# A change to a kernel

A Trainium2 kernel in raw Bass. Each change is traced through the code before it is run; then its result is given, and at the end why.

## The inputs

From the reference program:

~~~python
D_MODEL = 1024
BATCH = 1
SEQ = 512
DEPTH = 1
MEM_LEN = 256
EPS = 1e-6
POOL_WINDOWS = (2, 4, 8, 16)
POOL_GROUPS = len(POOL_WINDOWS)
POOL_GROUP_DIM = D_MODEL // 8
POOL_WIDTH = POOL_GROUPS * POOL_GROUP_DIM
MAX_WINDOW = max(POOL_WINDOWS)
SWA_HEAD_DIM = 64
SWA_HEADS = D_MODEL // SWA_HEAD_DIM
SWA_KV_HEADS = 2
SWA_GROUP = SWA_HEADS // SWA_KV_HEADS
SWA_WIDTH = SWA_HEADS * SWA_HEAD_DIM
SWA_KV_WIDTH = SWA_KV_HEADS * SWA_HEAD_DIM
WINDOW = 128
BLOCK = 128
ROPE_THETA = 10000.0
MEM_HEADS = 4
MEM_HEAD_DIM = D_MODEL // 8
MEM_WIDTH = MEM_HEADS * MEM_HEAD_DIM
N_BRANCHES = 3
IN_WIDTH = POOL_WIDTH + SWA_WIDTH + 2 * SWA_KV_WIDTH + MEM_WIDTH + N_BRANCHES * D_MODEL
PEER_HEADS = 8
N_KEYS = 128
N_EXPERTS = N_KEYS * N_KEYS
PEER_KEY_DIM = 256
PEER_HALF = PEER_KEY_DIM // 2
PEER_TOPK = 16
PEER_CHUNK = 128
NEG_INF = -1e30
kernel_name = "hybrid_pool_swa_mem_peer_block"
_drawn_inputs = setup_inputs
def setup_inputs(seed: int = 0) -> dict:
    key = jax.random.key(seed)
    ks = jax.random.split(key, 24)
    L, D = DEPTH, D_MODEL
    nrm = jax.random.normal
    x = nrm(ks[0], (BATCH, SEQ, D), jnp.float32)
    mem = nrm(ks[1], (BATCH, MEM_LEN, D), jnp.float32)
    positions = (jnp.arange(SEQ, dtype=jnp.int32)[None, :]
                 + jax.random.randint(ks[2], (BATCH, 1), 0, 1024, dtype=jnp.int32))
    return {
        "x": x,
        "mem": mem,
        "positions": positions,
        "norm1_g": 1.0 + 0.05 * nrm(ks[3], (L, D), jnp.float32),
        "mem_norm_g": 1.0 + 0.05 * nrm(ks[4], (L, D), jnp.float32),
        "w_in": nrm(ks[5], (L, D, IN_WIDTH), jnp.float32) * D ** -0.5,
        "w_pool": nrm(ks[6], (L, POOL_GROUPS, POOL_GROUP_DIM, POOL_GROUP_DIM), jnp.float32) * POOL_GROUP_DIM ** -0.5,
        "pool_scale": 1.0 + 0.1 * nrm(ks[7], (L, POOL_WIDTH), jnp.float32),
        "attn_sinks": 0.5 * nrm(ks[8], (L, SWA_HEADS), jnp.float32),
        "w_mem_kv": nrm(ks[9], (L, D, 2 * MEM_WIDTH), jnp.float32) * D ** -0.5,
        "w_branch_pool": nrm(ks[10], (L, POOL_WIDTH, D), jnp.float32) * POOL_WIDTH ** -0.5,
        "w_branch_swa": nrm(ks[11], (L, SWA_WIDTH, D), jnp.float32) * SWA_WIDTH ** -0.5,
        "w_branch_mem": nrm(ks[12], (L, MEM_WIDTH, D), jnp.float32) * MEM_WIDTH ** -0.5,
        "w_out": nrm(ks[13], (L, D, D), jnp.float32) * D ** -0.5,
        "norm2_g": 1.0 + 0.05 * nrm(ks[14], (L, D), jnp.float32),
        "peer_w_q": nrm(ks[15], (L, D, PEER_HEADS * PEER_KEY_DIM), jnp.float32) * D ** -0.5,
        "peer_sub_keys": nrm(ks[16], (L, PEER_HEADS, 2, N_KEYS, PEER_HALF), jnp.float32) * PEER_HALF ** -0.5,
        "peer_u": nrm(ks[17], (L, N_EXPERTS, D), jnp.float32) * D ** -0.5,
        "peer_v": nrm(ks[18], (L, N_EXPERTS, D), jnp.float32) * 0.5,
        "final_norm_g": 1.0 + 0.05 * nrm(ks[19], (D,), jnp.float32),
    }
def setup_inputs(seed=0):
    import zlib
    import numpy as np
    out = dict(_drawn_inputs(seed))
    spreads = {}
    factors = {'mem_norm_g': 3.722, 'attn_sinks': 8.0}
    for name, (base, spread) in spreads.items():
        noise = np.random.default_rng([zlib.crc32(name.encode()), seed]).standard_normal(out[name].shape)
        drawn = base * np.exp(spread * noise) if base else spread * noise
        out[name] = __import__('jax').numpy.asarray(drawn.astype(out[name].dtype))
    for name, factor in factors.items():
        out[name] = (out[name] * factor).astype(out[name].dtype)
    return out
~~~

## The kernel

This version passes the check below. Parts that the changes do not touch are left out, as marked.

~~~python
import math
from contextlib import ExitStack
import concourse.bass as bass
import numpy as np
from concourse import mybir
T, D, P = 512, 1024, 128
TT, KC = T // P, D // P
M = 256
MT = M // P
TD = T - P
DENSE = slice(P, T)
HEAD, WINDOW = 64, 128
POOL_WINDOWS = (2, 4, 8, 16)
PAD = max(POOL_WINDOWS)
PEER_H, TOPK, NKEYS = 8, 16, 128
HK = PEER_H * TOPK
NEXP = NKEYS * NKEYS
NI = NEXP // P
NEG = -1e30
BELOW = -3.0e38
EPS = 1e-6
# ... lines 22 to 27 stand in the diff
S_EV = S_U + NI
CHUNKS = S_EV + NI
RAW = 4
Q_ORDER = [q // 2 + 4 * (q % 2) for q in range(8)]
R_KM, R_K, R_V, R_POOL, R_Q, R_QM, R_PQ, R_U = 0, 4, 5, 6, 10, 18, 22, 38
I_PLAIN, I_GATES = 60, 48
I_SPREAD = 2
# ... lines 35 to 65 left out
def build(nc, dram, out):
    f32, f32r, f16, u32, i32 = (mybir.dt.float32, mybir.dt.float32r, mybir.dt.float16,
                                mybir.dt.uint32, mybir.dt.int32)
    ACT, ALU, AX = mybir.ActivationFunctionType, mybir.AluOpType, mybir.AxisListType
    with ExitStack() as ctx:
# ... lines 71 to 94 left out
        ident = keep("ident", [P])
        gains = keep("gains", [3, KC])
        pscale = keep("pscale", [4])
        sinks = keep("sinks", [16])
# ... lines 99 to 105 left out
        mx = keep("mx", [8])
        mcap = keep("mcap", [8])
        negm = keep("negm", [8])
        sdiff = keep("sdiff", [8])
        sexp = keep("sexp", [8])
        rsum = keep("rsum", [8])
        den = keep("den", [8])
        rinv = keep("rinv", [8])
# ... lines 114 to 127 left out
        mask = a("mask", [2, 2 * WINDOW])
        kdup = a("kdup", [2, WINDOW + T])
        v_sb = a("v_sb", [2, TT, HEAD])
# ... lines 131 to 134 left out
        qr = a("qr", [2, T])
# ... lines 136 to 138 left out
        probT = a("probT", [2, T])
        g = Place(y.at)
        mg_hi = g("mg_hi", [KC, T], f32r)
        mg_lo = g("mg_lo", [KC, T], f32r)
        sg = g("sg", [3, T])
        part = g("part", [3, T])
# ... lines 145 to 152 left out
        prob = (prob0, prob1)
# ... lines 154 to 197 left out
        both01 = ctx.enter_context(nc.psum_tensor("both01", [P, 1024], f32))
        bank = [both01[:, 0:512], both01[:, 512:1024]]
# ... lines 200 to 205 left out
        hi_ready, lo_ready, chunk_used = sem("hi_ready"), sem("lo_ready"), sem("chunk_used")
        value_lo_ready = sem("value_lo_ready")
        proj_read = sem("proj_read")
# ... lines 209 to 219 left out
        swapped, rotated = sem("swapped"), sem("rotated")
        k_ready, v_ready, v_turned = sem("k_ready"), sem("v_ready"), sem("v_turned")
        pooled, mixed = sem("pooled"), sem("mixed")
        y_hi, y_lo = sem("y_hi"), sem("y_lo")
        scored, score_read, capped = sem("scored"), sem("score_read"), sem("capped")
        expd, prob_ready = sem("expd"), sem("prob_ready")
        probT_done, probT_read = sem("probT_done"), sem("probT_read")
        attended = sem("attended")
        gated, branch_read = sem("gated"), sem("branch_read")
        merged, merged_hi, merged_lo = sem("merged"), sem("merged_hi"), sem("merged_lo")
# ... lines 230 to 374 left out
        def _(pool):
            step = Steps(pool, pool_step)
            step(pool.memset(ident[:, :], 0.0))
            pool.affine_select(out=ident[:, :], in_=ident[:, :], compare_op=ALU.not_equal, fill=1.0,
                               base=0, pattern=[[-1, P]], channel_multiplier=1).then_inc(consts, 1)
            step(pool.memset(mask[:, :, :], 0.0))
            for f in range(2):
                step(pool.affine_select(out=mask[:, f, :], in_=mask[:, f, :], compare_op=ALU.is_ge, fill=NEG,
                                        base=WINDOW, pattern=[[-1, 2 * WINDOW]], channel_multiplier=1))
                step(pool.affine_select(out=mask[:, f, :], in_=mask[:, f, :], compare_op=ALU.is_ge, fill=NEG,
                                        base=-1, pattern=[[1, 2 * WINDOW]], channel_multiplier=-1))
            step(pool.affine_select(out=mask[:, 0, :], in_=mask[:, 0, :], compare_op=ALU.is_ge, fill=NEG,
                                    base=-WINDOW, pattern=[[1, 2 * WINDOW]], channel_multiplier=0))
# ... lines 388 to 393 left out
            def low(n, k, pieces=1):
                pool.wait_ge(hi_ready, n + 1)
                for at in range(0, D, D // pieces):
                    cols = slice(at, at + D // pieces)
# ... lines 398 to 425 left out
        def _(pe):
            passes = ((w_hi, 0), (w_hi, 1), (w_lo, 0))
            def chunk(n):
                pe.wait_ge(lo_ready, n + 1)
            def product(dst, slot, rhs, k0=0, k1=KC, r0=0, used=True, before=None):
                for k in range(k0, k1):
                    if before is not None:
                        before(k)
                    for wi, (w, low) in enumerate(passes):
                        last = pe.matmul(dst, w[:, slot, k * P:(k + 1) * P], rhs[low][:, r0 + k - k0, :],
                                         start=(k == k0 and wi == 0), stop=(k == k1 - 1 and wi == 2))
                if used:
                    last.then_inc(chunk_used, 1)
                return last
            def dense_product(dst, n, slot):
# ... lines 441 to 449 left out
                last.then_inc(chunk_used, 1)
            hT = (hT_hi, hT_lo)
            memT = (memT_hi, memT_lo)
            yT = (yT_hi, yT_lo)
            def project(n, rn, rhs, cols=T, strict=False, before=None):
                chunk(n)
                if strict:
                    pe.wait_ge(proj_read, rn)
                elif rn >= 2:
                    pe.wait_ge(proj_read, rn - 1)
                product(bank[0 if strict else rn % 2][:, 0:cols], n % 2, rhs, before=before)
            def turn(src, tok_ready, base, k, first=False):
                if k >= 4 or not first:
                    pe.wait_ge(turned_lo, base + max(k - 3, 0))
# ... lines 464 to 469 left out
            def split_ready(base):
                return lambda k: pe.wait_ge(turned_lo, base + k + 1)
# ... lines 472 to 483 left out
            for q in range(4):
# ... lines 485 to 492 left out
                last.then_inc(chunk_used, 1)
# ... lines 494 to 497 left out
            def turn_values():
                pe.wait_ge(proj_read, R_V + 1)
                for t in range(TT):
                    last = pe.transpose(bank[5][:, t * P:(t + 1) * P], vT[:, t * P:(t + 1) * P], ident[:, :])
                last.then_inc(v_turned, 1)
            def mix(gi):
                pe.wait_ge(pooled, gi + 1)
                if gi >= 2:
                    pe.wait_ge(y_lo, gi - 1)
                pe.matmul(bank[6 + gi % 2][:, :], wpool[:, gi, :], ub[:, PAD:], start=True,
                          stop=True).then_inc(mixed, 1)
            for gi in range(4):
                project(S_POOL + gi, R_POOL + gi, hT)
                if gi == 0:
                    turn_values()
                else:
                    mix(gi - 1)
# ... lines 515 to 545 stand in the diff
                    for n in (2 * j, 2 * j + 1):
                        for half in range(2):
# ... lines 548 to 553 stand in the diff
                    for n in (2 * j, 2 * j + 1):
                        for half in range(2):
                            last = pe.matmul(bank[1][:, n * P:(n + 1) * P], vm[:, half, u * P:(u + 1) * P],
                                             probT[:, j, (n % 2 * 2 + half) * P:(n % 2 * 2 + half + 1) * P],
                                             start=(half == 0), stop=(half == 1))
                last.then_inc(attended, 1)
            pe.wait_ge(vm_read, 1)
            pe.wait_ge(v_ready, 1)
            pe.wait_ge(k_ready, 1)
            for u in range(8):
                kv = u % 2
                pe.wait_ge(rotated, 1 + u + 1)
                if u >= 1:
                    pe.wait_ge(score_read, 4 * u)
                for n in range(TT):
                    for h in range(2):
                        last = pe.matmul(bank[2 + 2 * h + n // 2][:, n % 2 * 2 * WINDOW:(n % 2 + 1) * 2 * WINDOW],
                                         qr[h * HEAD:(h + 1) * HEAD, u % 2, n * P:(n + 1) * P],
                                         kdup[h * HEAD:(h + 1) * HEAD, kv, n * P:n * P + 2 * WINDOW],
                                         start=True, stop=True)
                        if n % 2:
                            last.then_inc(scored, 1)
# ... lines 576 to 583 stand in the diff
                for n in range(TT):
                    last = pe.matmul(mem_scores(u, n), qr[:, u % 2, n * P:(n + 1) * P], kmT[:, u, :],
# ... lines 586 to 615 stand in the diff
                        before(t)
                    for w, low_l in ((w_hi, 0), (w_lo, 0), (w_hi, 1)):
                        for half in range(2):
                            last = pe.matmul(bank[2 * t + half][:, :], lhs[low_l][:, t * P:(t + 1) * P],
                                             w[:, slot, half * 512:(half + 1) * 512],
                                             start=first and low_l == 0 and w is w_hi, stop=final and low_l == 1)
                    if final and t < TT - 1:
# ... lines 623 to 637 stand in the diff
            def next_turn(k):
                if k + 4 < KC:
                    turn(x2n, MT + TT + 1, 2 * KC, k + 4)
                pe.wait_ge(turned_lo, 2 * KC + k + 1)
            def queries(c0, dc, before=None):
                rn = R_PQ + dc
                chunk(c0 + (S_PQ + dc))
                pe.wait_ge(proj_read, c0 + (rn - 1))
                product(bank[rn % 2][:, :], (S_PQ + dc) % 2, hT, before=before)
            def sub_scores(c0, dc):
                b = dc % 2
                pe.wait_ge(proj_read, c0 + (R_PQ + dc + 1))
                pe.wait_ge(sub_read, c0 + (dc + 1))
# ... lines 651 to 662 left out
            def experts(i0, di):
                n, rn = S_U + di, R_U + di
                pe.wait_ge(proj_read, rn - 1 + i0)
# ... lines 666 to 695 left out
            def weigh(i0, di, first=False, final=False):
# ... lines 697 to 705 left out
                for t in range(1, TT):
                    if first and t == TT - 1:
                        pe.wait_ge(proj_read, R_U + NI)
# ... lines 709 to 723 left out
                last.then_inc(chunk_used, 1)
# ... lines 725 to 732 left out
        def _(act):
# ... lines 734 to 736 left out
            def split(base, loop=0):
                slot = base % RAW
                act.wait_ge(raw_loaded[slot], loop * (16 // RAW) + (base // RAW + 1) * 16)
                if base >= 2:
                    act.wait_ge(chunk_used, loop + (base - 1))
                act.activation(w_hi[:, base % 2, :], raw[:, slot, :], ACT.Copy).then_inc(hi_ready, 1)
# ... lines 743 to 748 left out
            act.activation(std[:, 0:MT], ssum[:, 0:MT], ACT.Sqrt, scale=1.0 / D,
                           bias=eps[:, :]).then_inc(std_ready, 1)
# ... lines 751 to 753 left out
            for k in range(KC):
                act.wait_ge(turned, k + 1)
                act.activation(memT_hi[:, k, :], bank[k][:, 0:M], ACT.Copy,
                               scale=gains[:, 1, k:k + 1]).then_inc(turned_hi, 1)
            def deviation(dst, src, t, col):
                step(act.activation(dst[:, t, :], src[:, t, :], ACT.Square, accum_out=ssum[:, col:col + 1]))
                act.activation(std[:, col:col + 1], ssum[:, col:col + 1], ACT.Sqrt, scale=1.0 / D,
                               bias=eps[:, :]).then_inc(std_ready, 1)
            def turn_high(gain, base, k):
                act.wait_ge(turned, base + k + 1)
                act.activation(hT_hi[:, k, :], bank[4 + k % 4][:, :], ACT.Copy,
                               scale=gains[:, gain, k:k + 1]).then_inc(turned_hi, 1)
# ... lines 766 to 768 left out
            for h in range(4):
# ... lines 770 to 772 left out
                act.wait_ge(chunk_used, S_KM + h + 1)
                split(S_KM + h + 2)
                act.activation(kmT[:, h, :], bank[(R_KM + h) % 2][:, 0:M], ACT.Copy).then_inc(proj_read, 1)
# ... lines 776 to 786 left out
            act.activation(sinT[:, :], sinT[:, :], ACT.Sin, scale=freq[:, 1:2]).then_inc(sines, 1)
            def swap(j, rn, n):
                act.wait_ge(chunk_used, n + 1)
# ... lines 790 to 795 left out
                last.then_inc(swapped, 1)
# ... lines 797 to 799 left out
            act.wait_ge(chunk_used, S_V + 1)
            act.wait_ge(proj_read, R_K + 1)
            act.activation(vT[:, :], bank[R_V % 2][:, :], ACT.Copy).then_inc(proj_read, 1)
# ... lines 803 to 809 left out
            def place_values():
                act.wait_ge(v_turned, 1)
                vb = bank[5][:, :].rearrange("p (t c) -> p t c", t=TT)
                for kv in range(2):
                    last = act.activation(v_sb[:, kv, :, :], vb[:, :, kv * HEAD:(kv + 1) * HEAD], ACT.Copy)
                last.then_inc(v_ready, 1)
            def mix_high(gi):
                act.wait_ge(mixed, gi + 1)
                act.activation(yT_hi[:, gi, :], bank[6 + gi % 2][:, :], ACT.Copy,
                               scale=pscale[:, gi:gi + 1]).then_inc(y_hi, 1)
            for gi in range(4):
                split(S_POOL + gi + 2)
                if gi == 0:
                    double_keys()
                if gi == 1:
                    place_values()
                if gi >= 1:
                    mix_high(gi - 1)
            split(S_Q + 2)
            swap(1, R_Q, S_Q)
            mix_high(3)
            def next_q(n, ahead=True):
                if ahead:
                    split(S_Q + n + 3)
                if n + 1 < 8:
                    swap(2 + n, R_Q + n + 1, S_Q + n + 1)
# ... lines 836 to 845 stand in the diff
                                   ACT.Copy).then_inc(probT_read, 1)
            def outputs_high(row, made):
# ... lines 848 to 896 stand in the diff
                act.wait_ge(x2_ready, t + 1)
                deviation(x2n, x_sb, t, t)
            split(S_OUT + KC - 1 + 2)
            for k in range(KC):
                turn_high(2, 2 * KC, k)
            with act.Fori(0, 2 * PEER_H - 4 + 1, 4) as c0:
                for dc in range(4):
                    base = S_PQ + dc
                    act.wait_ge(chunk_used, base + 1 + c0)
                    split(base + 2, loop=c0)
                    act.activation(qs[:, dc % 2, :], bank[(R_PQ + dc) % 2][:, :], ACT.Copy).then_inc(proj_read, 1)
            def gelu(i0, di, j0):
                base = S_U + di
                split(base + 2, loop=i0)
                act.wait_ge(chunk_used, base + 1 + i0)
# ... lines 912 to 914 left out
                act.activation(abuf[:, di % 4, :], bank[6 + (R_U + di) % 2][:, 0:TD],
                               ACT.Gelu_apprx_tanh).then_inc(proj_read, 1)
                if di % 2:
                    at = di % 4 // 2
                    act.wait_ge(proj_read, i0 + (R_U + di + 1))
# ... lines 920 to 928 left out
            act.activation(FV[:, :, :], FV[:, :, :], ACT.Exp).then_inc(exp_final, 1)
# ... lines 930 to 932 left out
            def gates_out(b0, first=False):
                for half in range(2):
                    if not first:
                        act.wait_ge(g_stored[half], b0 * (4 * 16))
                    for k in range(PER):
                        di = half * PER + k
                        gelu(b0 * (2 * PER) + I_PLAIN, di, b0 * PER + I_PLAIN // 2)
                        for b in range(2):
                            act.wait_ge(gate_mm, b0 * (4 * PER) + (2 * di + b + 1))
                            t0 = k * TOK_I + b * TOK_I // 2
                            act.activation(gstage[:, half, :, t0:t0 + TOK_I // 2].rearrange("p i t -> p t i"),
                                           bank[2 + b][:, :].rearrange("p (t i) -> p t i", i=NKEYS),
                                           ACT.Copy, scale=1.0 / GATE_SCALE).then_inc(gate_read, 1)
# ... lines 946 to 948 left out
            def weigh_high(i0, di):
                act.wait_ge(weighted, i0 + (di + 1))
                act.activation(wT_hi[:, di % 2, :], wf[:, di % 2, :], ACT.Copy).then_inc(weighted_hi, 1)
# ... lines 952 to 972 left out
            for t in range(TT):
                act.wait_ge(x3_ready, t + 1)
                step(act.activation(junk[:, :], x_sb[:, t, :], ACT.Square, accum_out=ssum[:, t:t + 1]))
                act.activation(std[:, t:t + 1], ssum[:, t:t + 1], ACT.Sqrt, scale=1.0 / D,
                               bias=eps[:, :]).then_inc(final_std, 1)
        @block.vector
        def _(dve):
# ... lines 980 to 984 left out
            def normalise(dst, src, t, col):
                dve.tensor_scalar(dst[:, t, :], src[:, t, :], rstd[:, col:col + 1], None, ALU.mult).then_inc(normed, 1)
# ... lines 987 to 991 left out
            for k in range(KC):
                dve.wait_ge(turned_hi, k + 1)
                dve.scalar_tensor_tensor(out=memT_lo[:, k, :], in0=bank[k][:, 0:M],
                                         scalar=gains[:, 1, k:k + 1], in1=memT_hi[:, k, :].bitcast(f32),
                                         op0=ALU.mult, op1=ALU.subtract).then_inc(turned_lo, 1)
# ... lines 997 to 1010 left out
            for made, (dst, quarter) in enumerate(((sinT, 0.0), (cosT, 0.25))):
# ... lines 1012 to 1016 left out
                step(dve.scalar_tensor_tensor(out=posf, in0=turns, scalar=-c3, in1=dst[:, :], op0=ALU.mult, op1=ALU.add))
                step(dve.tensor_scalar(turns, posf, quarter * two_pi, limit, ALU.add, ALU.min))
                dve.tensor_scalar(dst[:, :], turns, -limit, None, ALU.max).then_inc(angles, 1)
                dve.wait_ge(angles, made + 1)
            dve.wait_ge(consts, 2)
            for gi, w in enumerate(POOL_WINDOWS):
                last = dve.tensor_scalar(rcnt[:, gi, :], rcnt[:, gi, :], float(w), None, ALU.min)
            step(last)
            step(dve.reciprocal(rcnt[:, :, :], rcnt[:, :, :]))
            def turn_low(gain, base):
                for k in range(KC):
                    dve.wait_ge(turned_hi, base + k + 1)
                    dve.scalar_tensor_tensor(out=hT_lo[:, k, :], in0=bank[4 + k % 4][:, :],
                                             scalar=gains[:, gain, k:k + 1], in1=hT_hi[:, k, :].bitcast(f32),
                                             op0=ALU.mult, op1=ALU.subtract).then_inc(turned_lo, 1)
# ... lines 1032 to 1040 stand in the diff
                dve.tensor_tensor(dst, dst, swp[:, :], ALU.add).then_inc(rotated, 1)
            rotate(0, R_K, k_rot[:, :])
            def window(gi):
                dve.wait_ge(chunk_used, S_POOL + gi + 1)
                if gi == 0:
                    dve.wait_ge(proj_read, R_V + 1)
                if gi >= 1:
                    dve.wait_ge(pooled, gi)
                dve.tensor_copy(sA[:, PAD:], bank[(R_POOL + gi) % 2][:, :]).then_inc(proj_read, 1)
                dve.wait_ge(proj_read, R_POOL + gi + 1)
                if gi >= 1:
                    dve.wait_ge(mixed, gi)
                step(dve.tensor_scalar(ub[:, PAD:], sA[:, PAD:], -1.0, None, ALU.mult))
# ... lines 1054 to 1062 left out
                dve.tensor_tensor(ub[:, PAD:2 * PAD], dst[:, PAD:2 * PAD], ub[:, PAD:2 * PAD],
                                  ALU.add).then_inc(pooled, 1)
            def mix_low(gi):
                dve.wait_ge(y_hi, gi + 1)
                dve.scalar_tensor_tensor(out=yT_lo[:, gi, :], in0=bank[6 + gi % 2][:, :],
                                         scalar=pscale[:, gi:gi + 1], in1=yT_hi[:, gi, :].bitcast(f32),
                                         op0=ALU.mult, op1=ALU.subtract).then_inc(y_lo, 1)
            for gi in range(4):
                window(gi)
                if gi >= 1:
                    mix_low(gi - 1)
            rotate(1, R_Q, qr[:, 0, :])
            mix_low(3)
            def outputs_low(row, made):
                dve.wait_ge(y_hi, made)
                dve.tensor_tensor(yT_lo[:, row, :], bank[1][:, :], yT_hi[:, row, :].bitcast(f32),
# ... lines 1079 to 1121 stand in the diff
                    last = dve.reduce_max(mx[:, n:n + 1], mem_scores(u, n), AX.X)
                step(last)
                dve.wait_ge(probT_done, 28 if u == 0 else 32 + 2 * (u - 1))
                dve.tensor_scalar(negm[:, 0:TT], mx[:, 0:TT], -(P ** -0.5), None, ALU.mult).then_inc(capped, 1)
                if u == 0:
                    outputs_low(8 + 7, 12)
                dve.wait_ge(score_read, 32 + 4 * (u + 1))
                dve.wait_ge(prob_ready, 32 + 4 * u)
                step(dve.reciprocal(rinv[:, 0:TT], rsum[:, 0:TT]))
                for n in range(TT):
                    dve.tensor_scalar(prob[u % 2][:, n, 0, :], prob[u % 2][:, n, 0, :], rinv[:, n:n + 1], None,
                                      ALU.mult).then_inc(prob_ready, 1)
                if u >= 1:
                    outputs_low(4 + u - 1, 12 + u)
            outputs_low(4 + 3, 16)
            dve.sem_inc(branch_read, 3)
            first_step, per_turn = step.value, 1
            with dve.Fori(0, KC) as c:
# ... lines 1140 to 1146 stand in the diff
                dve.tensor_tensor(part[:, 0, :], part[:, 0, :], part[:, 1, :], ALU.add).then_inc(merged, 1)
                dve.wait_ge(merged_hi, c + 1)
                dve.tensor_tensor(mg_lo[:, bass.ds(c, 1), :], part[:, 0:1, :],
                                  mg_hi[:, bass.ds(c, 1), :].bitcast(f32), ALU.subtract).then_inc(merged_lo, 1)
                dve.wait_ge(merged_lo, c + 1)
                assert step.made == per_turn
            step.value = first_step + per_turn * KC
            for t in range(TT):
                if t < TT - 1:
                    dve.wait_ge(summed, t + 1)
                else:
                    dve.wait_ge(chunk_used, S_PQ)
                for half in range(2):
                    cols = slice(half * 512, (half + 1) * 512)
                    last = dve.tensor_tensor(x_sb[:, t, cols], x_sb[:, t, cols], bank[2 * t + half][:, :], ALU.add)
# ... lines 1162 to 1189 left out
            dve.wait_ge(proj_read, R_U)
# ... lines 1191 to 1197 left out
            def expert_dot(k0, dk):
                slot = dk % SLOTS
                dve.wait_ge(gathered[slot], k0 * (16 // SLOTS) + (dk // SLOTS + 1) * 16)
# ... lines 1201 to 1339 left out
            def weigh(i0, di, first=False):
# ... lines 1341 to 1344 left out
                if not first:
                    dve.wait_ge(chunk_used, i0 + (S_EV + di - 1))
                tiles = "p (b t) -> p b t"
                dve.tensor_tensor(wf[:, di % 2, :].rearrange(tiles, b=BLOCKS),
                                  a_in[:, di % 8, :].rearrange(tiles, b=BLOCKS),
                                  g_in[:, di // GROUP, :, di % GROUP, :], ALU.mult).then_inc(weighted, 1)
                dve.wait_ge(hi_ready, i0 + (S_EV + di + 1))
                if first:
                    dve.wait_ge(chunk_used, S_EV + di - 1)
                dve.tensor_tensor(w_lo[:, di % 2, :], raw[:, (S_EV + di) % RAW, :], w_hi[:, di % 2, :].bitcast(f32),
                                  ALU.subtract).then_inc(value_lo_ready, 1)
                dve.wait_ge(weighted_hi, i0 + (di + 1))
                dve.tensor_tensor(wT_lo[:, di % 2, :], wf[:, di % 2, :], wT_hi[:, di % 2, :].bitcast(f32),
                                  ALU.subtract).then_inc(weighted_lo, 1)
# ... lines 1359 to 1384 left out
            dve.tensor_tensor(x_sb[:, 0, :], x_sb[:, 0, :], both01[:, :], ALU.add).then_inc(x3_ready, 1)
            for t in range(1, TT):
                if t < TT - 1:
                    dve.wait_ge(summed, TT - 1 + t)
                else:
                    dve.wait_ge(chunk_used, CHUNKS)
                for half in range(2):
                    cols = slice(half * 512, (half + 1) * 512)
                    last = dve.tensor_tensor(x_sb[:, t, cols], x_sb[:, t, cols], bank[2 * t + half][:, :], ALU.add)
                last.then_inc(x3_ready, 1)
            for t in range(TT):
                dve.wait_ge(final_std, t + 1)
                step(dve.reciprocal(rstd[:, t:t + 1], std[:, t:t + 1]))
                dve.scalar_tensor_tensor(out=x_sb[:, t, :], in0=x_sb[:, t, :], scalar=rstd[:, t:t + 1],
                                         in1=gfin[:, :], op0=ALU.mult, op1=ALU.mult).then_inc(final_ready, 1)
def layout(inputs):
# ... lines 1401 to 1404 left out
    k0 = q0 + swa_w
# ... lines 1406 to 1408 left out
    def cols(w, idx):
        w = w[:, idx]
        return w.reshape(-1, P, P).transpose(1, 0, 2).reshape(P, -1)
    chunks = [cols(w_kv, slice(h * P, (h + 1) * P)) for h in range(4)]
    vals = w_kv[:, 4 * P:].reshape(KC, P, T)
    chunks += [vals[2 * q:2 * q + 2].transpose(1, 0, 2).reshape(P, D) for q in range(4)]
    chunks.append(cols(w_in, slice(k0, k0 + P)))
    chunks.append(cols(w_in, slice(v0, v0 + P)))
    chunks += [cols(w_in, slice(gi * P, (gi + 1) * P)) for gi in range(4)]
    chunks += [cols(w_in, slice(q0 + c * P, q0 + (c + 1) * P)) for c in Q_ORDER]
    chunks += [cols(w_in, slice(m0 + h * P, m0 + (h + 1) * P)) for h in range(4)]
    pm = np.concatenate([f("w_branch_pool")[0], f("w_branch_mem")[0]], axis=0)
    sw = f("w_branch_swa")[0].reshape(8, P, D)[Q_ORDER].reshape(D, D)
# ... lines 1422 to 1429 stand in the diff
    stream = np.concatenate([np.stack(chunks), u, f("peer_v")[0].reshape(NI, P, D),
                             f("peer_u")[0].reshape(NI, P, D)], axis=0)
    assert stream.shape == (CHUNKS + NI, P, D)
    half = HEAD // 2
    inv = (10000.0 ** (-np.arange(half, dtype=np.float64) / half)).astype(np.float32)
    sign = np.where(np.arange(P) % HEAD < half, -1.0, 1.0).astype(np.float32)
    freq = np.stack([inv[np.arange(P) % half], sign], axis=1)
    gains = np.stack([f(n)[0].reshape(KC, P).T for n in ("norm1_g", "mem_norm_g", "norm2_g")], axis=1)
    return {
# ... lines 1439 to 1442 left out
        "sinks": f("attn_sinks").reshape(8, 2)[Q_ORDER].reshape(1, 16),
# ... lines 1444 to 1464 left out
~~~

## The check

Each version is built for the chip and then run in the instruction-level simulator with its race detector on. The run must end, and the outputs must be finite and agree with the reference within bounds. A version can fail by a data race, a semaphore race, a deadlock, NaN or inf, wrong values, a read of memory that it has not written, or a refusal by the build. The simulator fills memory that was never written with NaN and refuses most reads of bytes that still belong to an earlier tile. The race detector takes semaphore waits and drains, with what follows from them, as order. Queue order serves between TensorE's matmuls and transposes, except in the row-tile case below; on another engine it does not order a compute instruction's write after an earlier compute instruction's read, whatever the distance. It also counts as data races, when nothing orders them, two engines on one PSUM bank and 32-partition quadrant, reads included; two matmuls from different row tiles of one tiling mode into one bank and quadrant; and two Pool instructions in which different Q7 cores both read or both write the same 16 partitions, the cores being counted from each operand's start partition. A wait on an engine's compute instruction covers its earlier compute instructions. Most reads of SBUF or PSUM bytes last written under another tensor's name are refused, padding included.

## Change 1, to the kernel above

~~~diff
--- before.py
+++ after.py
@@ -22,6 +22,7 @@
 S_KM, S_VM, S_K, S_V, S_POOL = 0, 4, 8, 9, 10
 S_Q, S_QM, S_GATE = 14, 22, 26
 GATE_CHUNKS = 5
+GATE_BANKS, BRANCH_BANKS = (0, 2, 3), (1, 5, 4)
 S_OUT = S_GATE + GATE_CHUNKS * KC
 S_PQ = S_OUT + KC
 S_U = S_PQ + 2 * PEER_H
@@ -515,31 +516,50 @@
             for u in range(2):
                 project(S_Q + u, R_Q + u, hT)
             mix(3)
-            def window_values(u):
+            def query_part(n, rn, swaps, k0, k1):
+                if k0 == 0:
+                    chunk(n)
+                    pe.wait_ge(proj_read, rn)
+                    if swaps is not None:
+                        pe.wait_ge(swapped, swaps)
+                for k in range(k0, k1):
+                    for wi, (w, low) in enumerate(passes):
+                        last = pe.matmul(bank[0][:, :], w[:, n % 2, k * P:(k + 1) * P], hT[low][:, k, :],
+                                         start=(k == 0 and wi == 0), stop=(k == KC - 1 and wi == 2))
+                if k1 == KC:
+                    last.then_inc(chunk_used, 1)
+            def window_values(u, *query):
                 kv = u % 2
-                for n in range(TT + 1):
-                    if n < TT:
-                        pe.wait_ge(prob_ready, 4 * u + n + 1)
-                        if 4 * u + n >= 2:
-                            pe.wait_ge(probT_read, 4 * u + n - 1)
+                def turn_block(n):
+                    pe.wait_ge(prob_ready, 4 * u + n + 1)
+                    if 4 * u + n >= 2:
+                        pe.wait_ge(probT_read, 4 * u + n - 1)
+                    for h in range(2):
+                        for half in range(n == 0, 2):
+                            last = pe.transpose(bank[6 + n % 2][:, (2 * h + half) * P:(2 * h + half + 1) * P],
+                                                prob[u % 2][:, n, h, half * P:(half + 1) * P], ident[:, :])
+                    last.then_inc(probT_done, 1)
+                def value_block(n):
+                    pe.wait_ge(probT_read, 4 * u + n + 1)
+                    first = int(n == 0)
+                    for half in range(first, 2):
                         for h in range(2):
-                            for half in range(n == 0, 2):
-                                last = pe.transpose(bank[6 + n % 2][:, (2 * h + half) * P:(2 * h + half + 1) * P],
-                                                    prob[u % 2][:, n, h, half * P:(half + 1) * P], ident[:, :])
-                        last.then_inc(probT_done, 1)
-                    if n == 0 and u >= 1:
+                            last = pe.matmul(bank[1][h * HEAD:(h + 1) * HEAD, n * P:(n + 1) * P],
+                                             v_sb[:, kv, n - 1 + half, :],
+                                             probT[:, n % 2, (2 * h + half) * P:(2 * h + half + 1) * P],
+                                             start=(half == first), stop=(half == 1))
+                    return last
+                for j in range(2):
+                    turn_block(2 * j)
+                    turn_block(2 * j + 1)
+                    query_part(*query, 3 * j, 3 * j + 3)
+                    if j == 0 and u >= 1:
                         pe.wait_ge(y_lo, 4 + u)
-                    if n >= 1:
-                        pe.wait_ge(probT_read, 4 * u + n)
-                        first = int(n == 1)
-                        for half in range(first, 2):
-                            for h in range(2):
-                                last = pe.matmul(bank[1][h * HEAD:(h + 1) * HEAD, (n - 1) * P:n * P],
-                                                 v_sb[:, kv, n - 2 + half, :],
-                                                 probT[:, (n - 1) % 2, (2 * h + half) * P:(2 * h + half + 1) * P],
-                                                 start=(half == first), stop=(half == 1))
+                    value_block(2 * j)
+                    last = value_block(2 * j + 1)
                 last.then_inc(attended, 1)
-            def memory_values(u):
+                query_part(*query, 6, KC)
+            def memory_values(u, between):
                 for j in range(2):
                     pe.wait_ge(prob_ready, 32 + 4 * u + 2 * j + 2)
                     pe.wait_ge(probT_read, 32 + 2 * u + j - 1)
@@ -548,6 +568,7 @@
                             last = pe.transpose(bank[6 + j][:, (n % 2 * 2 + half) * P:(n % 2 * 2 + half + 1) * P],
                                                 prob[u % 2][:, n, 0, half * P:(half + 1) * P], ident[:, :])
                     last.then_inc(probT_done, 1)
+                between()
                 pe.wait_ge(y_lo, 12 + u)
                 for j in range(2):
                     pe.wait_ge(probT_read, 32 + 2 * u + j + 1)
@@ -576,8 +597,13 @@
                 if u == 1:
                     pe.wait_ge(y_lo, 4)
                 if u >= 1:
-                    window_values(u - 1)
-                project(S_Q + u + 2, R_Q + u + 2, hT, strict=(u > 0))
+                    window_values(u - 1, S_Q + u + 2, R_Q + u + 2, 1 + u + 2 if u < 7 else None)
+                else:
+                    project(S_Q + u + 2, R_Q + u + 2, hT)
+            def branch_gate(c0, dc, b):
+                n = S_GATE + GATE_CHUNKS * dc + b
+                chunk(c0 * GATE_CHUNKS + n)
+                product(bank[GATE_BANKS[b]][:, :], n % 2, hT)
             for u in range(4):
                 pe.wait_ge(proj_read, R_QM + u + 1)
                 pe.wait_ge(score_read, 32 if u < 2 else 32 + 4 * (u - 1))
@@ -586,30 +612,41 @@
                                      start=True, stop=True)
                     if n % 2:
                         last.then_inc(scored, 1)
-                if u in (1, 2):
-                    project(S_QM + u + 1, R_QM + u + 1, hT, strict=True)
                 if u == 0:
-                    window_values(7)
+                    window_values(7, S_QM + 2, R_QM + 2, None)
+                elif u == 1:
+                    memory_values(0, lambda: query_part(S_QM + 3, R_QM + 3, None, 0, KC))
+                elif u == 2:
+                    pe.wait_ge(proj_read, R_QM + 4)
+                    memory_values(1, lambda: branch_gate(0, 0, 0))
                 else:
-                    memory_values(u - 1)
-            memory_values(3)
-            with pe.Fori(0, KC - 2 + 1, 2) as c0:
+                    pe.wait_ge(score_read, 44)
+                    memory_values(2, lambda: branch_gate(0, 0, 1))
+            memory_values(3, lambda: branch_gate(0, 0, 2))
+            def branches(c0, dc, before=None):
+                n = S_GATE + GATE_CHUNKS * dc + 3
+                if before is None:
+                    pe.wait_ge(branch_read, c0 * 3 + (3 * dc + 3))
+                else:
+                    before()
+                chunk(c0 * GATE_CHUNKS + n)
+                product(bank[5][:, :], n % 2, yT, 0, 8, 8)
+                chunk(c0 * GATE_CHUNKS + (n + 1))
+                if dc == 0:
+                    pe.wait_ge(y_lo, 16)
+                product(bank[1][:, :], (n + 1) % 2, yT, 0, 4, 0, used=False)
+                product(bank[4][:, :], (n + 1) % 2, yT, 4, 8, 4)
+            def gates_and_branches(c0, dc):
+                for b in range(3):
+                    if b == 0:
+                        pe.wait_ge(gated, c0 * 3 + (3 * dc + 3))
+                    branch_gate(c0, dc, b)
+                branches(c0, dc)
+            branches(0, 0, before=lambda: pe.wait_ge(score_read, 48))
+            gates_and_branches(0, 1)
+            with pe.Fori(2, KC - 2 + 1, 2) as c0:
                 for dc in range(2):
-                    for b in range(3):
-                        n = S_GATE + GATE_CHUNKS * dc + b
-                        chunk(c0 * GATE_CHUNKS + n)
-                        if b == 0:
-                            pe.wait_ge(gated, c0 * 3 + (3 * dc + 3))
-                        if b == 1 and dc == 0:
-                            pe.wait_ge(y_lo, 16)
-                        product(bank[b][:, :], n % 2, hT)
-                    n = S_GATE + GATE_CHUNKS * dc + 3
-                    pe.wait_ge(branch_read, c0 * 3 + (3 * dc + 3))
-                    chunk(c0 * GATE_CHUNKS + n)
-                    product(bank[3][:, :], n % 2, yT, 0, 4, 0, used=False)
-                    product(bank[4][:, :], n % 2, yT, 4, 8, 4)
-                    chunk(c0 * GATE_CHUNKS + (n + 1))
-                    product(bank[5][:, :], (n + 1) % 2, yT, 0, 8, 8)
+                    gates_and_branches(c0, dc)
             def spread_sum(slot, lhs, first, final, before=None, order=range(TT)):
                 for t in order:
                     if before is not None:
@@ -623,15 +660,15 @@
                         last.then_inc(summed, 1)
                 last.then_inc(chunk_used, 1)
             def bank_free(t):
+                if t == 1:
+                    pe.wait_ge(gated, 3 * KC + 3)
                 if t == 0:
-                    pe.wait_ge(gated, 3 * KC + 3)
-                if t == 1:
                     pe.wait_ge(branch_read, 3 * KC + 3)
             for k in range(KC):
                 chunk(S_OUT + k)
                 pe.wait_ge(merged_lo, k + 1)
                 spread_sum((S_OUT + k) % 2, (mg_hi[:, k, :], mg_lo[:, k, :]), k == 0, k == KC - 1,
-                           before=bank_free if k == 0 else None, order=(3, 0, 1, 2) if k == 0 else range(TT))
+                           before=bank_free if k == 0 else None, order=(3, 1, 0, 2) if k == 0 else range(TT))
             pe.wait_ge(x2_ready, TT)
             for k in range(4):
                 turn(x2n, MT + TT + 1, 2 * KC, k)
@@ -836,10 +873,10 @@
                 else:
                     act.wait_ge(chunk_used, S_Q + n + 2)
                     act.activation(qr[:, (n + 1) % 2, :], bank[0][:, :], ACT.Copy).then_inc(proj_read, 1)
-            def turn_probs(count, made):
-                for n in range(count):
+            def turn_probs(count, made, first_n=0):
+                for n in range(first_n, count):
                     act.wait_ge(probT_done, made + n + 1)
-                    first = int(count == TT and n == 0)
+                    first = int(made < 32 and n == 0)
                     blocks = "p (h f q) -> p h f q"
                     act.activation(probT[:, n % 2, :].rearrange(blocks, h=2, f=2)[:, :, first:, :],
                                    bank[6 + n % 2][:, :].rearrange(blocks, h=2, f=2)[:, :, first:, :],
@@ -848,49 +885,54 @@
                 act.wait_ge(attended, made)
                 act.activation(yT_hi[:, row, :], bank[1][:, :], ACT.Copy).then_inc(y_hi, 1)
             for u in range(8):
-                next_q(u)
+                next_q(u, ahead=False)
                 if u >= 1:
-                    turn_probs(TT, 4 * (u - 1))
-                    outputs_high(8 + u - 1, u)
+                    turn_probs(2, 4 * (u - 1))
+                split(S_Q + u + 3)
                 act.wait_ge(capped, u + 1)
+                act.activation(sexp[:, :], sdiff[:, :], ACT.Exp)
                 pr = prob[u % 2]
                 for n in range(TT):
                     for h in range(2):
-                        act.activation(pr[:, n, h, :], pr[:, n, h, :], ACT.Exp, scale=HEAD ** -0.5,
-                                       bias=negm[:, 2 * n + h:2 * n + h + 1],
-                                       accum_out=rsum[:, 2 * n + h:2 * n + h + 1])
-                act.activation(sexp[:, :], sdiff[:, :], ACT.Exp).then_inc(expd, 1)
+                        last = act.activation(pr[:, n, h, :], pr[:, n, h, :], ACT.Exp,
+                                              bias=negm[:, 2 * n + h:2 * n + h + 1],
+                                              accum_out=rsum[:, 2 * n + h:2 * n + h + 1])
+                    if n % 2:
+                        last.then_inc(expd, 1)
+                    if n == 1 and u >= 1:
+                        turn_probs(TT, 4 * (u - 1), first_n=2)
+                if u >= 1:
+                    outputs_high(8 + u - 1, u)
             for u in range(4):
-                if u == 0:
-                    next_q(8)
-                    turn_probs(TT, 4 * 7)
-                    outputs_high(8 + 7, 8)
+                if u < 3:
+                    next_q(8 + u, ahead=False)
+                turn_probs(2, 28 if u == 0 else 32 + 2 * (u - 1))
+                split(S_Q + 8 + u + 3)
                 act.wait_ge(capped, 8 + u + 1)
                 for n in range(TT):
                     act.activation(prob[u % 2][:, n, 0, :], mem_scores(u, n), ACT.Exp, scale=P ** -0.5,
                                    bias=negm[:, n:n + 1], accum_out=rsum[:, n:n + 1]).then_inc(score_read, 1)
-                if u in (1, 2):
-                    next_q(8 + u, ahead=False)
-                if u >= 1:
-                    turn_probs(2, 32 + 2 * (u - 1))
-                    if u < 3:
-                        split(S_Q + 8 + u + 3)
-                    outputs_high(4 + u - 1, 8 + u)
+                if u == 0:
+                    turn_probs(TT, 28, first_n=2)
+                outputs_high(8 + 7 if u == 0 else 4 + u - 1, 8 + u)
             turn_probs(2, 32 + 2 * 3)
+            split(S_GATE + 3)
             outputs_high(4 + 3, 12)
             act.sem_inc(gated, 3)
-            with act.Fori(0, KC - 4 + 1, 4) as c0:
-                for dc in range(4):
-                    for q in range(GATE_CHUNKS):
-                        base = S_GATE + GATE_CHUNKS * dc + q
-                        split(base + 2, loop=c0 * GATE_CHUNKS)
-                        if q == 0:
-                            act.wait_ge(branch_read, c0 * 3 + (3 * dc + 3))
-                        if q < 3:
-                            act.wait_ge(chunk_used, c0 * GATE_CHUNKS + (base + 1))
-                            act.activation(sg[:, q, :], bank[q][:, :], ACT.Sigmoid).then_inc(gated, 1)
-                    act.wait_ge(merged, c0 + (dc + 1))
-                    act.activation(mg_hi[:, bass.ds(c0 + dc, 1), :], part[:, 0:1, :], ACT.Copy).then_inc(merged_hi, 1)
+            for c in range(KC):
+                base = S_GATE + GATE_CHUNKS * c
+                for q in range(GATE_CHUNKS):
+                    if c == 0 and q == 0:
+                        split(S_GATE + 4)
+                    if c > 0 or q > 2:
+                        split(base + q + 2)
+                    if q == 0:
+                        act.wait_ge(branch_read, 3 * c + 3)
+                    if q < 3:
+                        act.wait_ge(chunk_used, base + q + 1)
+                        act.activation(sg[:, q, :], bank[GATE_BANKS[q]][:, :], ACT.Sigmoid).then_inc(gated, 1)
+                act.wait_ge(merged, c + 1)
+                act.activation(mg_hi[:, c:c + 1, :], part[:, 0:1, :], ACT.Copy).then_inc(merged_hi, 1)
             for k in range(KC - 1):
                 split(S_OUT + k + 2)
             for t in range(TT):
@@ -1032,9 +1074,9 @@
             turn_low(0, KC)
             dve.wait_ge(sines, 2)
             def rotate_bank(j, rn, dst):
-                dve.wait_ge(swapped, j + 1)
                 dve.tensor_tensor(dst, bank[rn % 2 if j < 3 else 0][:, :], cosT[:, :], ALU.mult).then_inc(proj_read, 1)
             def rotate(j, rn, dst, bank_done=False):
+                dve.wait_ge(swapped, j + 1)
                 if not bank_done:
                     rotate_bank(j, rn, dst)
                 step(dve.tensor_tensor(swp[:, :], swp[:, :], sinT[:, :], ALU.mult))
@@ -1079,43 +1121,41 @@
                                   ALU.subtract).then_inc(y_lo, 1)
             for u in range(8):
                 pr = prob[u % 2]
-                pair = [b[:, :].rearrange("p (n h) -> p n h", h=2) for b in (mx, mcap, sdiff)]
+                turned_q = (2 + u, R_Q + u + 1, qr[:, (u + 1) % 2, :])
+                if u < 7:
+                    dve.wait_ge(chunk_used, S_Q + u + 2)
+                    rotate_bank(*turned_q)
                 if u >= 2:
                     dve.wait_ge(probT_done, 4 * (u - 1))
                 for b in range(4):
                     j, h = b // 2, b % 2
                     dve.wait_ge(scored, 4 * u + b + 1)
-                    seen = mask[:, :, :] if j == 0 else mask[:, 1:2, :].broadcast_to([P, 2, 2 * WINDOW])
-                    dve.tensor_tensor(pr[:, 2 * j:2 * j + 2, h, :],
-                                      bank[2 + 2 * h + j][:, :].rearrange("p (n k) -> p n k", n=2), seen,
-                                      ALU.add).then_inc(score_read, 1)
-                turned_q = (2 + u, R_Q + u + 1, qr[:, (u + 1) % 2, :])
-                if u < 7:
-                    rotate_bank(*turned_q)
-                for b in range(4):
-                    j, h = b // 2, b % 2
-                    if b == 0:
-                        dve.wait_ge(score_read, 4 * (u + 1))
-                    last = dve.reduce_max(pair[0][:, 2 * j:2 * j + 2, h:h + 1], pr[:, 2 * j:2 * j + 2, h, :], AX.X)
-                step(last)
+                    for n in (2 * j, 2 * j + 1):
+                        last = dve.tensor_tensor_reduce(
+                            pr[:, n, h, :], bank[2 + 2 * h + j][:, n % 2 * 2 * WINDOW:(n % 2 + 1) * 2 * WINDOW],
+                            mask[:, min(n, 1), :], HEAD ** -0.5, sinks[:, 2 * u + h:2 * u + h + 1], ALU.add, ALU.max,
+                            mcap[:, 2 * n + h:2 * n + h + 1])
+                    last.then_inc(score_read, 1)
+                dve.wait_ge(score_read, 4 * (u + 1))
                 snk = sinks[:, 2 * u:2 * u + 2].unsqueeze(1).broadcast_to([P, TT, 2])
-                step(dve.scalar_tensor_tensor(out=pair[1], in0=pair[0], scalar=HEAD ** -0.5, in1=snk,
-                                              op0=ALU.mult, op1=ALU.max))
                 dve.tensor_scalar(negm[:, :], mcap[:, :], -1.0, None, ALU.mult)
-                dve.tensor_tensor(pair[2], snk, pair[1], ALU.subtract).then_inc(capped, 1)
+                dve.tensor_tensor(sdiff[:, :].rearrange("p (n h) -> p n h", h=2), snk,
+                                  mcap[:, :].rearrange("p (n h) -> p n h", h=2), ALU.subtract).then_inc(capped, 1)
                 if u < 7:
                     dve.wait_ge(proj_read, R_Q + u + 2)
                     rotate(*turned_q, bank_done=True)
+                for j in range(2):
+                    cols = slice(4 * j, 4 * j + 4)
+                    dve.wait_ge(expd, 2 * u + j + 1)
+                    step(dve.tensor_tensor(den[:, cols], rsum[:, cols], sexp[:, cols], ALU.add))
+                    step(dve.reciprocal(rinv[:, cols], den[:, cols]))
+                    for n in (2 * j, 2 * j + 1):
+                        for h in range(2):
+                            last = dve.tensor_scalar(pr[:, n, h, :], pr[:, n, h, :],
+                                                     rinv[:, 2 * n + h:2 * n + h + 1], None, ALU.mult)
+                        last.then_inc(prob_ready, 1)
                 if u >= 1:
                     outputs_low(8 + u - 1, 4 + u)
-                dve.wait_ge(expd, u + 1)
-                step(dve.tensor_tensor(den[:, :], rsum[:, :], sexp[:, :], ALU.add))
-                step(dve.reciprocal(rinv[:, :], den[:, :]))
-                for n in range(TT):
-                    for h in range(2):
-                        last = dve.tensor_scalar(pr[:, n, h, :], pr[:, n, h, :],
-                                                 rinv[:, 2 * n + h:2 * n + h + 1], None, ALU.mult)
-                    last.then_inc(prob_ready, 1)
             for u in range(4):
                 for n in range(TT):
                     dve.wait_ge(scored, 32 + 2 * u + n // 2 + 1)
@@ -1140,7 +1180,7 @@
                 step.value, step.made = c * per_turn + first_step, 0
                 dve.wait_ge(gated, c * 3 + 6)
                 dve.wait_ge(chunk_used, c * GATE_CHUNKS + (S_GATE + GATE_CHUNKS))
-                for q, b in enumerate((3, 5, 4)):
+                for q, b in enumerate(BRANCH_BANKS):
                     dve.tensor_tensor(part[:, q, :], sg[:, q, :], bank[b][:, :], ALU.mult).then_inc(branch_read, 1)
                 dve.wait_ge(branch_read, c * 3 + 6)
                 step(dve.tensor_tensor(part[:, 1, :], part[:, 1, :], part[:, 2, :], ALU.add))
@@ -1422,8 +1462,8 @@
     for c in range(KC):
         for b in range(3):
             chunks.append(cols(w_in, slice(g0 + b * D + c * P, g0 + b * D + (c + 1) * P)))
+        chunks.append(cols(sw, slice(c * P, (c + 1) * P)))
         chunks.append(cols(pm, slice(c * P, (c + 1) * P)))
-        chunks.append(cols(sw, slice(c * P, (c + 1) * P)))
     chunks += list(f("w_out")[0].reshape(KC, P, D))
     chunks += [cols(f("peer_w_q")[0], slice(c * P, (c + 1) * P)) for c in range(2 * PEER_H)]
     u = f("peer_u")[0].reshape(NI, P, KC, P).transpose(0, 3, 2, 1).reshape(NI, P, D)
~~~

### Trace

1. Hunks in order.
 - `GATE_BANKS`, `BRANCH_BANKS` added: gates in banks 0, 2, 3; branches in 1, 5, 4.
 - PE: `query_part` splits a query projection into bank 0 over k ranges and adds a `swapped` wait; `window_values` goes block by block (banks 6, 7, 1); `memory_values` takes a `between` callback.
 - PE: the head loop passes query arguments; the memory loop places the first gates; branch loop peeled; w_out bank order changed.
 - ACT: `turn_probs` gains `first_n`; `sexp` is computed before the prob exps; `expd` counts two per u; splits move; gate loop unrolled.
 - DVE: the `swapped` wait moves from `rotate_bank` to `rotate`; `rotate_bank` runs at the top of iteration u behind `chunk_used`; mask, maximum and sink fused in `tensor_tensor_reduce`; normalisation in two halves; branch banks renamed.
 - layout: sw chunk now comes before pm.

2. Stream order. Per c the chunks are three gates, sw, pm. `branches` uses n = S_GATE+5dc+3 for `product(bank[5], ..., 0, 8, 8)`, eight k-tiles of sw on yT rows 8..15, then n+1 for pm on rows 0..3 (bank 1) and 4..7 (bank 4), with `used=False` on the first half. DVE pairs sg 0, 1, 2 with banks 1, 5, 4: pool, swa, mem. That agrees with the old (3, 5, 4).

3. Splits. Is any chunk skipped? Heads: `split(S_Q+u+3)` gives 17..24. Memory: 25..28. Then `split(S_GATE+3)` = 29, at c=0 q=0 `split(S_GATE+4)` = 30, q=3 gives 31, q=4 gives 32, and c=1 q=0 gives 33. Nothing is missing. Does 29 deadlock? It needs `chunk_used` 28, chunk 27, which is `branch_gate(0,0,1)` inside `memory_values(2)`; that needs `score_read` 44 from ACT's u=2 exps, earlier on ACT, and transposes already fed. No cycle there.

4. Fused scores. For u=0, b=0 (j=0, h=0): n=0, 1 read bank 2 columns 0..255 and 256..511, with masks 0 and 1. b=3 reads bank 5, n=2, 3, mask 1. The result is scaled by 1/8 and the exp drops its scale; `mcap` starts its max from the sink. One input is PSUM and one SBUF, which VectorE allows. `negm` reads `mcap` after `score_read` 4(u+1), covering all eight instructions. The next rewrite of `mcap` follows the `expd` wait, which ACT raises only after `capped`, so that write-after-read is ordered.

5. `sexp` and `rsum`. Is `sexp` complete when DVE adds it? `expd` 2u+1 is raised by the n=1, h=1 exp, after `sexp` on the same engine, and the wait covers earlier ones. The rewrite at u+1 waits `capped` u+2, after DVE's den reads. Closed. `rsum` columns 0..3 are complete at the first count, 4..7 at the second.

6. Query overwriting bank 0. For u=1, `query_part(S_Q+3, R_Q+3, 4, ...)` waits `proj_read` R_Q+3 = 13 and `swapped` 4. The previous query there is S_Q+2, swapped by `swap(3, ...)`, whose completion makes `swapped` 4, and rotated as R_Q+2, whose read makes `proj_read` 13. For u=7 `None` serves, because S_Q+8 is read only by ACT's copy. So PE's writes stay behind both readers. That extra wait raises a question: what now orders the two readers with each other?

7. Two readers of one bank. The old `rotate_bank` began with `dve.wait_ge(swapped, j + 1)`, so DVE read the projection after ACT's `swap` had finished. The new one begins directly with `dve.tensor_tensor(dst, bank[rn % 2 if j < 3 else 0][:, :], cosT...)`, and its caller has only `dve.wait_ge(chunk_used, S_Q + u + 2)`.
 ACT at the same point runs `next_q(u)`, which calls `swap(2 + u, R_Q + u + 1, S_Q + u + 1)`, whose first line waits `chunk_used` >= S_Q+u+2: the same count.
 First trip, u=0: rn = 11, j = 2. DVE reads all of bank 1 after `chunk_used` 16; ACT's swap(2) fetches the same query out of bank 1 after `chunk_used` 16. u=1: j = 3, bank 0, both after 17. u=6: j = 8, bank 0, both after 22. u=7 has no rotation.

8. Could another edge order them? The middle of `swap` is left out and unchanged. It cannot wait for DVE's read of its own bank: in the earlier code that read waited for this swap's `swapped`, and such a wait would have deadlocked. Waiting for `rotated` j to free `swp` only orders it after rotation j-1, which ends before `rotate_bank(j)`. So ACT is not behind DVE.
 Is DVE behind ACT? Before `rotate_bank(2+u)`, DVE's latest waits on ACT are, for u = 0, `y_hi` 4 in `mix_low(3)`, raised before the loop; for u >= 1, `expd` 2u and, for u >= 2, `y_hi` 4+u-1 in `outputs_low`, both raised in ACT's iteration u-1, before `next_q(u)`. The query's PE work waits at most for `swapped` of the previous swap. `dve.wait_ge(swapped, j + 1)` in `rotate` comes after the bank read with `bank_done=True`. No edge exists either way.

9. Is read against read a fault? The Trainium skill's PSUM page states that ScalarE and VectorE accesses to one bank and quadrant at once raise a collision, reads against reads included, and the check counts it as a data race. DVE's operand spans all four quadrants, so whichever partitions ACT reads lie in a shared quadrant.

10. Other places. `branch_gate(0,0,1)` in bank 2 follows `score_read` 44, so u=2's scores are read out; the exact banks of `mem_scores` are left out. `bank_free` pairs tile 1 (banks 2, 3) with `gated` and tile 0 (banks 0, 1) with `branch_read`; gate bank 0 was read before the branches finished, so that closes. `value_block` follows `probT_read` 4u+n+1.

11. Weighing: most of the reordering holds by its counts. The unordered ACT and DVE reads of the query bank stand on every trip from u=0 to u=6, first in bank 1 and then in bank 0, and precede anything else doubtful. The remaining uncertainty is the unseen body of `swap`. A data race on a PSUM bank is forecast.

Verdict before the run: it fails with a data race (chance of passing: 9 in 100).

### Result

The version failed with a data race.

~~~text
PsumBankConflict: PSUM bank conflict (core 0): DVE READ(both01) and the earlier Activation READ(both01) both use PSUM bank 1, partitions 0-31, and nothing orders them: the earlier instruction is Activation instruction #76 and engine DVE is only synchronized with Activation instructions through #74.
Prior Instruction I-5104 : ACT Activation out=[dt.float32@swp_93_set+16384:[[512, 32], [1, 512]]] in=[dt.float32@both01_set+512:[[1024, 32], [1, 512]], 0, 1, 0] func=ActivationFunctionType.Copy 
Current Instruction I-6629 : DVE TensorTensor wait:S[chunk_used]>=16 out=[dt.float32@qr_92_set+512:[[1024, 128], [1, 512]]] in=[dt.float32@both01_set+512:[[1024, 128], [1, 512]], dt.float32@cosT_83_set:[[512, 128], [1, 512]]] op=AluOpType.mult  update:S[proj_read]++1
  Fi
~~~

## Trying a fix

Steps 7 to 9 found it. DVE's TensorTensor I-6629, waiting only `chunk_used` >= 16, reads bank 1, as Activation #76 (I-5104, into `swp`) does, while DVE is synchronized through #74. The repair must put `swapped` j+1 ahead of every `rotate_bank` read, including the early reads of bank 0.

~~~diff
--- before.py
+++ after.py
@@ -1075,7 +1075,7 @@
             dve.wait_ge(sines, 2)
             def rotate_bank(j, rn, dst):
+                dve.wait_ge(swapped, j + 1)
                 dve.tensor_tensor(dst, bank[rn % 2 if j < 3 else 0][:, :], cosT[:, :], ALU.mult).then_inc(proj_read, 1)
             def rotate(j, rn, dst, bank_done=False):
-                dve.wait_ge(swapped, j + 1)
                 if not bank_done:
                     rotate_bank(j, rn, dst)
~~~

With `swapped` j+1 waited first, DVE's read follows ACT's on all seven early calls, and `rotate` stays covered because every path runs `rotate_bank` earlier. The swap of iteration u needs only the projection and, likely, the previous rotation, so no cycle appears. The early placement and the split normalisation stay. The risk is a second fault beyond the first head, in code the run never reached; the counts recounted there close. Chance of passing: 83 in 100.

The patched version passed the check.

The patched version passed, though not run on a chip: the simulator finds every early read of the query bank ordered behind ACT's swap. The patch cures the fault and keeps the call at the top of the trip. It gives up DVE's freedom to read before the swap has finished. What the forecast says of the swap's wait for the previous rotation is a guess at left-out lines, and it says so. The "must" in the text before the patch is too strong: the rule asks for an order in either direction, so a `swap` that waited for the `proj_read` count of DVE's read would order the pair too. That form was not run.

## Why change 1 failed

The rule, stated by the check and the Trainium skill's PSUM page, is that two engines on one bank and quadrant need an order even when both read. Before the change, the `swapped` wait stood inside `rotate_bank`, ahead of the read. A chip would be harmed too if the reads overlap: the skill page measured ScalarE read against VectorE read raising `PSUM_COLLISION`, colliding readers mostly getting wrong data.

The trace in hindsight. The forecast was right, by the real cause. Steps 7 and 8 decided it, and both hold. Step 8's account of what `swap` waits for rests partly on left-out lines, though its deadlock argument from the earlier order of waits needs none of them. The message settles that doubt for the first trip, u = 0; the trips u = 1..6 are not named in it and follow from the same lines. The patched version's pass bears out step 11's view that the rest of the reordering holds, as far as the check reaches.

To carry over. When a wait moves from before a PSUM read to after it, check what still orders that read against every other engine's access to the same bank and quadrant; a shared wait on the producer does not order two readers with each other.
